# A change to a kernel

A Trainium2 kernel in Tile. Each change is traced through the code before it is run; then its result is given, and at the end why.

## The inputs

From the reference program:

~~~python
D_MODEL = 2048
BATCH = 1
SEQ = 256
DEPTH = 1
N_BRANCH = 4
BRANCH_WIDTH = 512
EPS = 1e-6
N_MOD = 6
DA_HEADS = 4
DA_QK_DIM = 64
DA_V_DIM = 128
Q_BLOCK = 128
N_BUCKETS = 32
MAX_DISTANCE = 128
ML_HEADS = 4
ML_DIM = 128
ML_CONV = 4
GLA_HEADS = 4
GLA_DK = 64
GLA_DV = 128
GLA_RANK = 16
GLA_TAU = 16.0
CHUNK = 64
S5_CH = 16
S5_GROUPS = BRANCH_WIDTH // S5_CH
S5_STATE = 64
FFN_HIDDEN = -(-(8 * D_MODEL) // (3 * 256)) * 256
DA_QK_W = DA_HEADS * 2 * DA_QK_DIM
DA_V_W = DA_HEADS * DA_V_DIM
ML_W = ML_HEADS * ML_DIM
GLA_K_W = GLA_HEADS * GLA_DK
GLA_V_W = GLA_HEADS * GLA_DV
IN_SPLITS = (DA_QK_W, DA_QK_W, DA_V_W,
             ML_W, ML_W, ML_W, ML_W, ML_HEADS, ML_HEADS,
             GLA_K_W, GLA_K_W, GLA_V_W, GLA_V_W, GLA_RANK,
             BRANCH_WIDTH)
IN_WIDTH = sum(IN_SPLITS)
kernel_name = 'hybrid_gated_parallel_mixer_trunk'
~~~

The reference program's inputs, by name, type and shape:

~~~text
x: float32 [1, 256, 2048]
c: float32 [1, 2048]
ada_w: float32 [1, 2048, 12288]
ada_b: float32 [1, 12288]
norm_g: float32 [1, 4, 2048]
w_in: float32 [1, 2048, 5656]
rel_bias: float32 [32, 4]
diff_lambda: float32 [1, 4, 64]
ml_conv: float32 [1, 4, 1024]
ml_gate_b: float32 [1, 2, 4]
gla_wa2: float32 [1, 16, 256]
gla_ba: float32 [1, 256]
s5_a_re: float32 [1, 32, 64]
s5_a_im: float32 [1, 32, 64]
s5_log_dt: float32 [1, 32]
s5_b_re: float32 [1, 32, 64, 16]
s5_b_im: float32 [1, 32, 64, 16]
s5_c_re: float32 [1, 32, 16, 64]
s5_c_im: float32 [1, 32, 16, 64]
s5_d: float32 [1, 32, 16]
s5_glu_w: float32 [1, 512, 512]
s5_glu_b: float32 [1, 512]
w_branch: float32 [1, 4, 512, 2048]
w_gate: float32 [1, 4, 2048, 2048]
b_gate: float32 [1, 4, 2048]
w_out: float32 [1, 2048, 2048]
ffn_w_in: float32 [1, 2048, 11264]
ffn_w_out: float32 [1, 5632, 2048]
~~~

## The kernel

This version passes the check below.

~~~python
import math
from contextlib import ExitStack
import numpy as np
import concourse.bass as bass
import concourse.tile as tile
from concourse import mybir
from concourse._compat import with_exitstack
F32 = mybir.dt.float32
F32R = mybir.dt.float32r
I32 = mybir.dt.int32
AF = mybir.ActivationFunctionType
ALU = mybir.AluOpType
AX = mybir.AxisListType
PSUM = bass.MemoryType.PSUM
DRAM = bass.MemoryType.DRAM
P = 128
SEQ = 256
D = 2048
NK = D // P
HID = 5632
NJ = HID // P
EPS = 1e-6
LAM_INIT = 0.8 - 0.6 * math.exp(-0.3 * 0)
ROUNDS = (4, 4, 4, 4)
CH = 1024
NB = 4
NR = 3
NF4 = 15
NA = 4
NPRE = 1
AR = (0.5, 0.5, 0.5, 0.5)
AB = 1
NATIVE = ()
S5R = (0.67, 0.67, 0.67, 0.67)
NLEAD = 4
GROUPS = ("gl_r", "gl_v", "da_q", "da_k", "da_v", "s5_u", "ml_q", "ml_k", "ml_v", "ml_o", "gl_qk")
TOKEN_MAJOR = ("da_v", "ml_v", "ml_o", "gl_v", "gl_r")
NEG = -1.0e30
MAGIC = 12582912.0
TWO_PI = 2.0 * math.pi
PI_LO = 3.1415925
VP = {}
_o = 0
for _n, _w in (("ada_b", 96), ("norm_g", 64), ("b_gate", 64), ("glu_b", 4), ("s5_d", 4), ("gla_ba", 2),
               ("conv", 32), ("a_re", 16), ("a_im", 16), ("log_dt", 16), ("ml_gb", 2)):
    VP[_n] = (_o, _o + _w)
    _o += _w
VPW = _o
@with_exitstack
def trunk(ctx: ExitStack, tc: tile.TileContext, A: dict, out: bass.AP, dbg=None):
    nc = tc.nc
    ve, se, te, sy = nc.vector, nc.scalar, nc.tensor, nc.sync
    def tt(o, a, b, op):
        return ve.tensor_tensor(out=o, in0=a, in1=b, op=op)
    def ts(o, a, s1, s2, op0, op1=None):
        if op1 is None:
            return ve.tensor_scalar(out=o, in0=a, scalar1=s1, scalar2=None, op0=op0)
        return ve.tensor_scalar(out=o, in0=a, scalar1=s1, scalar2=s2, op0=op0, op1=op1)
    def stt(o, a, s, b, op0, op1, accum=None):
        return ve.scalar_tensor_tensor(out=o, in0=a, scalar=s, in1=b, op0=op0, op1=op1, accum_out=accum)
    def act(o, i, f, bias=None, scale=None, accum=None):
        kw = {}
        if bias is not None:
            kw["bias"] = bias
        if scale is not None:
            kw["scale"] = scale
        if accum is not None:
            kw["accum_out"] = accum
        return se.activation(out=o, in_=i, func=f, **kw)
    def mm(o, l, r, start, stop):
        return te.matmul(o, lhsT=l, rhs=r, start=start, stop=stop, skip_group_check=True)
    def tap(name, ap):
        if dbg is not None and name in dbg:
            sy.dma_start(dbg[name], ap)
    MUL, ADD, SUB, MAX, MIN = ALU.mult, ALU.add, ALU.subtract, ALU.max, ALU.min
    cp = ctx.enter_context(tc.tile_pool(name="cp", bufs=1))
    ring = ctx.enter_context(tc.tile_pool(name="ring", bufs=1))
    hxp = ctx.enter_context(tc.tile_pool(name="hxp", bufs=NK))
    pmm = ctx.enter_context(tc.tile_pool(name="pmm", bufs=4, space=PSUM))
    pmx = ctx.enter_context(tc.tile_pool(name="pmx", bufs=2, space=PSUM))
    ps5 = ctx.enter_context(tc.tile_pool(name="ps5", bufs=1, space=PSUM))
    def mmtile():
        return pmm.tile([P, 512], F32, name="mmt", tag="mmt")
    def mxtile():
        return pmx.tile([P, 512], F32, name="mxt", tag="mxt")
    early = [None]
    def load(src, ada=False):
        if ada and early[0] is not None:
            raw = early[0].tile([P, 2048], F32, name="raw0", tag="raw0", bufs=NA)
        else:
            raw = ring.tile([P, 2048], F32, name="raw", tag="raw", bufs=NR)
        w = src.shape[-1]
        sy.dma_start(raw[:, :w], src)
        return raw[:, :w]
    def split(raw, pool=None, nb=NB):
        pool = pool or ring
        parts = []
        for h in range(0, raw.shape[-1], CH):
            s = raw[:, h : min(h + CH, raw.shape[-1])]
            n = s.shape[-1]
            hi = pool.tile([P, CH], F32R, name="whi", tag="whi", bufs=nb)
            lo = pool.tile([P, CH], F32R, name="wlo", tag="wlo", bufs=nb)
            se.copy(hi[:, :n], s)
            tt(lo[:, :n], s, hi[:, :n].bitcast(F32), SUB)
            parts.append((hi, lo))
        def get(off, width):
            hi, lo = parts[off // CH]
            o = off % CH
            return hi[:, o : o + width], lo[:, o : o + width]
        return get
    def weights(src, pool=None, nb=NB):
        return split(load(src), pool, nb)
    cb = cp.tile([P, D], F32, name="cb")
    vp = cp.tile([P, VPW], F32, name="vp")
    ones = cp.tile([P, P], F32, name="ones")
    ve.memset(ones, 1.0)
    epst = cp.tile([P, 1], F32, name="epst")
    ve.memset(epst, EPS)
    def V(name):
        a, b = VP[name]
        return vp[:, a:b]
    mixers = ExitStack()
    f4 = mixers.enter_context(tc.tile_pool(name="f4", bufs=NF4))
    first = ExitStack()
    fp = first.enter_context(tc.tile_pool(name="fp", bufs=1))
    early[0] = fp
    def f4t(name):
        return f4.tile([P, 4, 256], F32, name=name, tag="f4")
    for q in range(2):
        t = f4t("crow").rearrange("p a b -> p (a b)")
        sy.dma_start(t[0:1, :], A["c_row"][:, q * 1024 : q * 1024 + 1024])
        for b in range(2):
            ps = mmtile()
            mm(ps, ones[0:1, :], t[0:1, b * 512 : b * 512 + 512], True, True)
            c = q * 1024 + b * 512
            act(cb[:, c : c + 512], ps, AF.Silu)
    ada = cp.tile([P, 96], F32, name="ada")
    def ada_tile(v, j):
        raw = load(A["ada"][v, j], ada=True)
        col = ada[:, v * 16 + j : v * 16 + j + 1]
        stt(raw, raw, 1.0, cb, MUL, MUL, accum=col)
        if v > 1 and j == 15:
            tt(ada[:, v * 16 : v * 16 + 16], ada[:, v * 16 : v * 16 + 16], vp[:, v * 16 : v * 16 + 16], ADD)
    for j in range(NPRE):
        ada_tile(0, j)
        ada_tile(1, j)
    sy.dma_start(vp, A["vp"])
    xq = []
    for q in range(4):
        t = f4t(f"xT{q}")
        sy.dma_start(t, A["xT"][:, 4 * q : 4 * q + 4, :])
        xq.append(t)
    pss = mxtile()
    for q in range(4):
        sq = f4t("sq")
        act(sq, xq[q], AF.Square)
        for k in range(4):
            mm(pss[:, :256], ones, sq[:, k, :], q == 0 and k == 0, q == 3 and k == 3)
    rb = fp.tile([P, 256], F32, name="rb")
    act(rb, pss[:, :256], AF.Sqrt, bias=epst, scale=1.0 / D)
    ve.reciprocal(out=rb, in_=rb)
    amul = cp.tile([P, 32], F32, name="amul")
    hx = []
    def chunks():
        for j in range(NK):
            for v in range(2):
                if j >= NPRE:
                    ada_tile(v, j)
                    yield
            x = xq[j // 4][:, j % 4, :]
            tt(ada[:, j : 32 : 16], ada[:, j : 32 : 16], vp[:, j : 32 : 16], ADD)
            t = hxp.tile([P, 512], F32R, name="hx", tag="hx")
            a = amul[:, j : j + 1]
            stt(a, ada[:, 16 + j : 17 + j], 1.0, vp[:, 96 + j : 97 + j], ADD, MUL)
            stt(x, x, a, rb, MUL, MUL)
            act(x, x, AF.Identity, bias=ada[:, j : j + 1])
            se.copy(t[:, 0:256], x)
            tt(t[:, 256:512], x, t[:, 0:256].bitcast(F32), SUB)
            hx.append(t)
            yield
    chunk_steps = chunks()
    def mm3(o, whl, xhl, start, stop):
        wh, wl = whl
        mm(o, wh, xhl[:, 0:256], start, False)
        mm(o, wh, xhl[:, 256:512], False, False)
        mm(o, wl, xhl[:, 0:256], False, stop)
    def mm3t(o, whl, xhl, tok, start, stop):
        wh, wl = whl
        xh = xhl[:, tok * P : tok * P + P]
        xl = xhl[:, 256 + tok * P : 256 + tok * P + P]
        mm(o, xh, wh, start, False)
        mm(o, xh, wl, False, False)
        mm(o, xl, wh, False, stop)
    proj = {}
    held = {"gl_r": [mxtile(), mxtile()],
            "gl_v": [ps5.tile([P, 512], F32, name="hs0", tag="ys"), ps5.tile([P, 512], F32, name="hs1", tag="bu")]}
    small = cp.tile([P, 256], F32, name="small")
    def group_mm(gname, banks, get, ks, f, l):
        for b in range(2):
            if gname in TOKEN_MAJOR:
                for i, (o, k) in enumerate(ks):
                    mm3t(banks[b], get(o * 512, 512), hx[k], b, f and i == 0, l and i == len(ks) - 1)
            else:
                for n in range(2):
                    for i, (o, k) in enumerate(ks):
                        mm3(banks[b][:, n * 256 : n * 256 + 256], get(o * 512 + (2 * b + n) * P, P),
                            hx[k], f and n == 0 and i == 0, l and i == len(ks) - 1)
    def group_out(gname, banks, first):
        if first:
            proj[gname] = f4t(gname)
        flat = proj[gname].rearrange("p a b -> p (a b)")
        for b in range(2):
            dst = flat[:, b * 512 : b * 512 + 512]
            if first:
                se.copy(dst, banks[b])
            else:
                tt(dst, banks[b], dst, ADD)
    def need(j):
        while len(hx) <= j:
            next(chunk_steps)
    k0 = 0
    for r, kr in enumerate(ROUNDS):
        last = r == len(ROUNDS) - 1
        ahead = 0 if last else 3 * ROUNDS[r + 1]
        rest = GROUPS
        if r == 0:
            lead, rest = GROUPS[:NLEAD], GROUPS[NLEAD:]
            lb = {g: held[g] if g in held else [mmtile(), mmtile()] for g in lead}
            for ka in range(0, kr, 2):
                kb = min(ka + 2, kr)
                need(kb - 1)
                for g, gname in enumerate(lead):
                    get = weights(A["w_in0"][g][:, ka * 512 : kb * 512])
                    group_mm(gname, lb[gname], get, [(k - ka, k) for k in range(ka, kb)], ka == 0, kb == kr)
            for gname in lead:
                if gname not in held:
                    group_out(gname, lb[gname], True)
        need(k0 + kr - 1)
        for i, gname in enumerate(rest):
            g = GROUPS.index(gname)
            gets = [weights(A[f"w_in{r}"][g][:, c : min(c + 2048, kr * 512)]) for c in range(0, kr * 512, 2048)]
            def get(off, width):
                return gets[off // 2048](off % 2048, width)
            keep = gname in held
            banks = held[gname] if keep else [mmtile(), mmtile()]
            group_mm(gname, banks, get, [(k, k0 + k) for k in range(kr)], r == 0 or not keep, True)
            if not keep or last:
                group_out(gname, banks, r == 0 or keep)
            for _ in range(ahead * (i + 1) // len(rest) - ahead * i // len(rest)):
                next(chunk_steps)
        get = weights(A[f"w_sm{r}"])
        bank = mmtile()
        for k in range(kr):
            mm3(bank[:, :256], get(k * P, P), hx[k0 + k], k == 0, k == kr - 1)
        if r == 0:
            se.copy(small, bank[:, :256])
        else:
            tt(small, bank[:, :256], small, ADD)
        k0 += kr
    for n in GROUPS:
        tap(n, proj[n])
    tap("small", small)
    tap("ada", ada)
    first.close()
    early[0] = None
    mt = mixers.enter_context(tc.tile_pool(name="mt", bufs=2, reuse_waits="tile"))
    def A1(shape, name):
        return mt.tile(shape, F32, name=name, tag="A1", bufs=6)
    def A2(shape, name):
        return mt.tile(shape, F32, name=name, tag="A2", bufs=5)
    ident = cp.tile([P, P], F32, name="ident")
    sy.dma_start(ident, A["ident"])
    tri = mt.tile([P, P], F32, name="tri", tag="tri", bufs=1)
    sy.dma_start(tri, A["tri"])
    biasT = f4t("biasT")
    nlam = mt.tile([P, 1], F32, name="nlam", tag="nlam", bufs=1)
    dpool = mixers.enter_context(tc.tile_pool(name="dpool", bufs=1, space=DRAM))
    otag = {}
    def otile(i, h):
        t = mt.tile([P, 256], F32, name=f"o{i}{h}", tag="o", bufs=8)
        otag[i, h] = t
        return t
    def put_o(i, src):
        for h in range(4):
            ps = mxtile()
            for tb in range(2):
                te.transpose(ps[:, tb * P : tb * P + P], src[:, tb, h * P : h * P + P], ident)
            se.copy(otile(i, h), ps[:, 0:256])
            yield
    def rms_scale(ss, n, c):
        act(ss, ss, AF.Sqrt, bias=epst[: ss.shape[0]], scale=1.0 / n)
        ve.reciprocal(out=ss, in_=ss)
        if c != 1.0:
            ts(ss, ss, c, None, MUL)
    def mixer_da():
        oh = A2([33, 384], "oh")
        sy.dma_start(oh, A["onehot"])
        rl = mt.tile([33, 4], F32, name="rl", tag="rl", bufs=1)
        sy.dma_start(rl, A["relb"])
        flip = A1([P, P], "flip")
        sy.dma_start(flip, A["flip"])
        dl = A1([P, 256], "dl")
        sy.dma_start(dl, A["dlam"].broadcast_to([P, 256]))
        ps = mxtile()
        mm(ps[:4, :384], rl, oh, True, True)
        srow = A2([4, 384], "srow")
        se.copy(srow, ps[:4, :384])
        sd = dpool.tile([4, 384], F32, name="sd")
        sy.dma_start(sd, srow)
        hank = f4t("hank")
        src = bass.AP(tensor=sd.tensor, offset=sd.offset, ap=[[1, P], [384, 4], [1, 256]])
        sy.dma_start(hank, src)
        yield
        for hp in range(2):
            ps = mxtile()
            for n in range(2):
                mm(ps[:, n * 256 : n * 256 + 256], flip, hank[:, 2 * hp + n, :], n == 0, True)
            se.copy(biasT[:, 2 * hp : 2 * hp + 2, :].rearrange("p a b -> p (a b)"), ps)
        dv = dl.rearrange("p (a b d) -> p a b d", a=2, b=2)
        pr = A1([P, 2, 64], "pr")
        tt(pr, dv[:, :, 0, :], dv[:, :, 1, :], MUL)
        d2 = mt.tile([P, 2], F32, name="d2", tag="d2", bufs=1)
        ve.tensor_reduce(out=d2, in_=pr, axis=AX.X, op=ADD)
        act(d2, d2, AF.Exp)
        tt(nlam, d2[:, 1:2], d2[:, 0:1], SUB)
        ts(nlam, nlam, LAM_INIT, None, SUB)
        tap("biasT", biasT)
        yield
        q, k, v = proj["da_q"], proj["da_k"], proj["da_v"].rearrange("p a b -> p (a b)").rearrange(
            "p (t f) -> p t f", t=2)
        ob = f4t("oda").rearrange("p a b -> p (a b)").rearrange("p (t f) -> p t f", t=2)
        ss = mt.tile([P, 8], F32, name="ssa", tag="ssa", bufs=1)
        for h in range(4):
            L = [A2([P, 384], "lg") for _ in range(2)]
            st = mt.tile([P, 12], F32, name="st", tag="st")
            for m in range(2):
                ps = mxtile()
                pr = slice(m * 64, m * 64 + 64)
                mm(ps[:, 0:P], q[pr, h, 0:P], k[pr, h, 0:P], True, True)
                mm(ps[:, P:384], q[pr, h, P:256], k[pr, h, :], False, True)
                stt(L[m][:, 0:P], ps[:, 0:P], 0.125, biasT[:, h, P:256], MUL, ADD)
                stt(L[m][:, P:384], ps[:, P:384], 0.125, biasT[:, h, :], MUL, ADD)
            yield
            for tb, js in ((0, slice(0, P)), (1, slice(P, 384))):
                for m in range(2):
                    c = 2 * tb + m
                    ve.tensor_reduce(out=st[:, c : c + 1], in_=L[m][:, js], axis=AX.X, op=MAX, negate=True)
                    act(L[m][:, js], L[m][:, js], AF.Exp, bias=st[:, c : c + 1], accum=st[:, 4 + c : 5 + c])
            ve.reciprocal(out=st[:, 8:12], in_=st[:, 4:8])
            ts(st[:, 9:12:2], st[:, 9:12:2], nlam, None, MUL)
            yield
            for tb in range(2):
                J = P * (tb + 1)
                js = slice(0, P) if tb == 0 else slice(P, 384)
                c = 8 + 2 * tb
                ts(L[0][:, js], L[0][:, js], st[:, c : c + 1], None, MUL)
                stt(L[0][:, js], L[1][:, js], st[:, c + 1 : c + 2], L[0][:, js], MUL, ADD)
                pt = mxtile()
                for jb in range(tb + 1):
                    te.transpose(pt[:, jb * P : jb * P + P], L[0][:, (tb + jb) * P : (tb + jb) * P + P], ident)
                pT = A1([P, 256], "pT")
                se.copy(pT[:, :J], pt[:, :J])
                yield
                po = mxtile()
                for jb in range(tb + 1):
                    mm(po[:, :P], pT[:, jb * P : jb * P + P], v[:, jb, h * P : h * P + P], jb == 0, jb == tb)
                o = ob[:, tb, h * P : h * P + P]
                se.copy(o, po[:, :P])
                junk = A1([P, P], "jk")
                act(junk, o, AF.Square, accum=ss[:, tb * 4 + h : tb * 4 + h + 1])
            yield
        rms_scale(ss, P, 1.0 - LAM_INIT)
        o8 = ob.rearrange("p t (h e) -> p (t h) e", h=4)
        tt(o8, o8, ss.unsqueeze(2).broadcast_to([P, 8, P]), MUL)
        tap("o_a", ob)
        yield
        yield from put_o(0, ob)
    def log_sigmoid(z, e):
        act(e, z, AF.Abs)
        act(e, e, AF.Exp, scale=-1.0)
        act(e, e, AF.Ln, bias=1.0)
        stt(z, z, 0.0, e, MIN, SUB)
    def mixer_ml():
        sel = A2([4, 4, P], "sel")
        sy.dma_start(sel, A["sel"])
        qc, kc = f4t("mlqc"), f4t("mlkc")
        for src, dst, t0 in ((proj["ml_q"], qc, 0), (proj["ml_k"], kc, 4)):
            for j in range(4):
                w = V("conv")[:, (t0 + j) * 4 : (t0 + j) * 4 + 4]
                act(dst[:, j, :], src[:, j, :], AF.Copy, scale=w[:, 3:4])
                for s in (1, 2, 3):
                    stt(dst[:, j, s:], src[:, j, : 256 - s], w[:, 3 - s : 4 - s], dst[:, j, s:], MUL, ADD)
                yield
            act(dst, dst, AF.Silu)
            yield
        so = proj["ml_o"]
        act(so, so, AF.Sigmoid)
        ps = mxtile()
        mm(ps[:4, 0:256], ident[:, 0:4], small, True, True)
        mm(ps[:4, 256:512], ident[:, 4:8], small, False, True)
        gb = V("ml_gb")
        u = A1([4, 256], "mlu")
        lf = A1([4, 256], "mlf")
        act(u, ps[:4, 0:256], AF.Identity, bias=gb[:4, 0:1])
        act(lf, ps[:4, 256:512], AF.Identity, bias=gb[:4, 1:2])
        log_sigmoid(lf, A1([4, 256], "mle"))
        yield
        cm = A1([4, 256], "mcm")
        Bc = A1([4, 256], "mB")
        zr4 = A1([4, 256], "mz")
        ve.memset(zr4, 0.0)
        ve.tensor_tensor_scan(out=Bc, data0=zr4, data1=lf, initial=0.0, op0=ADD, op1=ADD)
        tt(u, u, Bc, SUB)
        ve.tensor_tensor_scan(out=cm, data0=zr4, data1=u, initial=0.0, op0=ADD, op1=MAX)
        tt(Bc, Bc, cm, ADD)
        act(Bc, Bc, AF.Exp, scale=-1.0)
        yield
        psc = mxtile()
        for b in range(2):
            mm(psc[:, b * 4 : b * 4 + 4], u[:, b * P : b * P + P], ident[:4, 0:4], b == 0, True)
        for b in range(2):
            mm(psc[:, 8 + b * 4 : 12 + b * 4], Bc[:, b * P : b * P + P], ident[:4, 0:4], False, True)
        col = mt.tile([P, 16], F32, name="mcol", tag="mcol", bufs=1)
        se.copy(col, psc[:, 0:16])
        yield
        v = proj["ml_v"].rearrange("p a b -> p (a b)").rearrange("p (t f) -> p t f", t=2)
        sov = so.rearrange("p a b -> p (a b)").rearrange("p (t f) -> p t f", t=2)
        ob = f4t("oml").rearrange("p a b -> p (a b)").rearrange("p (t f) -> p t f", t=2)
        trib = tri.unsqueeze(1).broadcast_to([P, 4, P])
        for hp in range(2):
            pb = mxtile()
            for n in range(2):
                mm(pb[:, n * 256 : n * 256 + 256], sel[:, 2 * hp + n, :], cm, n == 0, True)
            M = A2([P, 4, P], "mM")
            tt(M, pb.rearrange("p (a b) -> p a b", b=P), trib, ADD)
            E = []
            for n in range(2):
                h = 2 * hp + n
                e = A2([P, 384], "mE")
                act(e[:, 0:128], M[:, 2 * n, :], AF.Exp, bias=col[:, h : h + 1])
                act(e[:, 128:256], pb[:, n * 256 + 128 : n * 256 + 256], AF.Exp, bias=col[:, h : h + 1])
                act(e[:, 256:384], M[:, 2 * n + 1, :], AF.Exp, bias=col[:, 4 + h : 5 + h])
                E.append(e)
            yield
            for n in range(2):
                h = 2 * hp + n
                e = E[n]
                ps = mxtile()
                mm(ps[:, 0:256], kc[:, h, 0:P], qc[:, h, :], True, True)
                mm(ps[:, 256:384], kc[:, h, P:256], qc[:, h, P:256], False, True)
                stt(e, ps[:, 0:384], float(P) ** -0.5, e, MUL, MUL)
                yield
                nm = mxtile().rearrange("p (t f) -> p t f", t=2)
                hs = slice(h * P, h * P + P)
                mm(nm[:, 0, 0:P], e[:, 0:128], v[:, 0, hs], True, True)
                mm(nm[:, 0, P : P + 1], e[:, 0:128], ones[:, 0:1], False, True)
                mm(nm[:, 1, 0:P], e[:, 128:256], v[:, 0, hs], False, False)
                mm(nm[:, 1, 0:P], e[:, 256:384], v[:, 1, hs], False, True)
                mm(nm[:, 1, P : P + 1], e[:, 128:256], ones[:, 0:1], False, False)
                mm(nm[:, 1, P : P + 1], e[:, 256:384], ones[:, 0:1], False, True)
                dn = mt.tile([P, 2], F32, name="mdn", tag="mdn")
                act(dn, nm[:, :, P], AF.Abs)
                tt(dn, dn, col[:, 8 + h : 16 : 4], MAX)
                ve.reciprocal(out=dn, in_=dn)
                for tb in range(2):
                    stt(ob[:, tb, hs], nm[:, tb, 0:P], dn[:, tb : tb + 1], sov[:, tb, hs], MUL, MUL)
                yield
        tap("o_b", ob)
        yield from put_o(1, ob)
    def mixer_gl():
        act(proj["gl_r"], proj["gl_r"], AF.Silu)
        wa = A1([P, 256], "wa")
        sy.dma_start(wa, A["wa2"])
        masks = f4t("gmask").rearrange("p a b -> p (a b)").rearrange("p (l j) -> p l j", l=8)
        sy.dma_start(masks, A["gmask"])
        ps = mxtile()
        for n in range(2):
            mm(ps[:, n * 256 : n * 256 + 256], wa[:, n * P : n * P + P], small, n == 0, True)
        z = A2([P, 512], "gz")
        for n in range(2):
            act(z[:, n * 256 : n * 256 + 256], ps[:, n * 256 : n * 256 + 256], AF.Identity,
                bias=V("gla_ba")[:, n : n + 1])
        log_sigmoid(z, A2([P, 512], "gle"))
        yield
        bc = A2([P, 512], "gbc")
        zero = A1([P, 256], "gzero")
        ve.memset(zero, 0.0)
        for n in range(2):
            ve.tensor_tensor_scan(out=bc[:, n * 256 : n * 256 + 256], data0=zero,
                                  data1=z[:, n * 256 : n * 256 + 256], initial=0.0, op0=ADD, op1=ADD)
        qk = proj["gl_qk"].rearrange("p a b -> p (a b)")
        v = proj["gl_v"].rearrange("p a b -> p (a b)").rearrange("p (t f) -> p t f", t=2)
        att = f4t("gatt").rearrange("p a b -> p (a b)").rearrange("p (r h j) -> p r h j", r=2, h=4)
        ve.memset(att, 0.0)
        atx = A2([P, 2, 2, P], "gatx")
        yield
        def products(qs, ks, lvl):
            for par in range(2):
                ps = mxtile().rearrange("p (h j) -> p h j", h=4)
                pr = slice(par * 64, par * 64 + 64)
                if lvl == "x":
                    for hh in range(2):
                        o = hh * 256
                        mm(ps[:, hh, :], ks[pr, o : o + P], qs[pr, o + P : o + 256], hh == 0, True)
                    se.copy(atx[:, par], ps[:, 0:2, :])
                else:
                    for c in range(4):
                        o = c * P
                        mm(ps[:, c, :], ks[pr, o : o + P], qs[pr, o : o + P], c == 0, True)
                    ve.copy_predicated(
                        out=att[:, par],
                        mask=masks[:, lvl : lvl + 1, :].bitcast(I32).broadcast_to([P, 4, P]), data=ps)
        products(qk[:, 0:512], qk[:, 512:1024], 7)
        yield
        for li, L in enumerate((128, 64, 32, 16, 8, 4, 2, 1)):
            nb = 512 // (2 * L)
            E = A2([P, 512], "gE")
            bv = bc.rearrange("p (n l) -> p n l", l=2 * L)
            tt(E.rearrange("p (n l) -> p n l", l=2 * L), bv,
               bv[:, :, L - 1 : L].broadcast_to([P, nb, 2 * L]), SUB)
            act(E, E, AF.Abs)
            act(E, E, AF.Exp, scale=-1.0 / 16.0)
            qe = A2([P, 512], "gqe")
            ke = A2([P, 512], "gke")
            tt(qe, qk[:, 0:512], E, MUL)
            tt(ke, qk[:, 512:1024], E, MUL)
            yield
            products(qe, ke, "x" if L == 128 else li - 1)
            yield
        ob = f4t("ogl").rearrange("p a b -> p (a b)").rearrange("p (t f) -> p t f", t=2)
        rr = proj["gl_r"].rearrange("p a b -> p (a b)").rearrange("p (t f) -> p t f", t=2)
        for tb in range(2):
            ps = mxtile()
            for h in range(4):
                hs = slice(h * P, h * P + P)
                mm(ps[:, hs], att[:, h % 2, (h // 2) * 2 + tb, :], v[:, tb, hs], h == 0, tb == 0)
                if tb == 1:
                    mm(ps[:, hs], atx[:, h % 2, h // 2, :], v[:, 0, hs], False, True)
            ss = mt.tile([P, 4], F32, name="gss", tag="gss")
            for h in range(4):
                junk = A1([P, P], "jk")
                act(junk, ps[:, h * P : h * P + P], AF.Square, scale=0.125, accum=ss[:, h : h + 1])
            rms_scale(ss, P, 0.125)
            for h in range(4):
                hs = slice(h * P, h * P + P)
                stt(ob[:, tb, hs], ps[:, hs], ss[:, h : h + 1], rr[:, tb, hs], MUL, MUL)
            yield
        tap("o_c", ob)
        yield from put_o(2, ob)
    def mixer_s5():
        sp = mt.tile([P, 20, 16], F32, name="sp", tag="sp", bufs=1)
        are, aim, ldt = V("a_re"), V("a_im"), V("log_dt")
        (dt, mag, th, k_, r_, si, co, t0, t1, den, nr, ni, fr, fi, ph, pl, t2, t3) = (sp[:, i, :] for i in range(18))
        act(dt, ldt, AF.Exp)
        tt(mag, dt, are, MUL)
        act(mag, mag, AF.Exp)
        tt(th, dt, aim, MUL)
        ts(k_, th, 1.0 / TWO_PI, MAGIC, MUL, ADD)
        ts(k_, k_, MAGIC, None, SUB)
        c1 = 6.28125
        c2 = float(np.array(int(np.float32(TWO_PI - c1).view(np.int32)) & ~0xFFF, np.int32).view(np.float32))
        c3 = TWO_PI - c1 - c2
        stt(r_, k_, -c1, th, MUL, ADD)
        stt(r_, k_, -c2, r_, MUL, ADD)
        stt(r_, k_, -c3, r_, MUL, ADD)
        ts(r_, r_, PI_LO, -PI_LO, MIN, MAX)
        act(si, r_, AF.Sin)
        act(t0, r_, AF.Abs)
        hp = mt.tile([P, 1], F32, name="hp", tag="hp", bufs=1)
        ve.memset(hp, math.pi / 2)
        act(co, t0, AF.Sin, bias=hp, scale=-1.0)
        yield
        ts(ph, r_, 1.0 / TWO_PI, 192.0, MUL, ADD)
        ts(ph, ph, 192.0, None, SUB)
        stt(pl, ph, -c1, r_, MUL, ADD)
        stt(pl, ph, -c2, pl, MUL, ADD)
        stt(pl, ph, -c3, pl, MUL, ADD)
        ts(pl, pl, 1.0 / TWO_PI, None, MUL)
        stt(nr, co, 1.0, mag, MUL, MUL)
        ts(nr, nr, -1.0, None, ADD)
        tt(ni, si, mag, MUL)
        tt(den, are, are, MUL)
        tt(t0, aim, aim, MUL)
        tt(den, den, t0, ADD)
        ve.reciprocal(out=den, in_=den)
        tt(fr, nr, are, MUL)
        tt(t0, ni, aim, MUL)
        tt(fr, fr, t0, ADD)
        tt(fr, fr, den, MUL)
        tt(fi, ni, are, MUL)
        tt(t0, nr, aim, MUL)
        tt(fi, fi, t0, SUB)
        tt(fi, fi, den, MUL)
        yield
        iota = mt.tile([P, 256], F32, name="iota", tag="iota", bufs=1)
        sy.dma_start(iota, A["iota"])
        u = proj["s5_u"]
        z = u
        def sbt(shape, name):
            return mt.tile(shape, F32, name=name, tag="sb", bufs=5)
        for n in range(4):
            bd = sbt([P, 2, 4, 32], "bd")
            sy.dma_start(bd, A["s5_b"][:, :, 4 * n : 4 * n + 4, :])
            cd = sbt([P, 2, 4, 32], "cd")
            sy.dma_start(cd, A["s5_c"][:, :, 4 * n : 4 * n + 4, :])
            ts(cd[:, 1], cd[:, 1], -1.0, None, MUL)
            frb = fr[:, 4 * n : 4 * n + 4].unsqueeze(2).broadcast_to([P, 4, 32])
            fib = fi[:, 4 * n : 4 * n + 4].unsqueeze(2).broadcast_to([P, 4, 32])
            ba = sbt([P, 2, 4, 32], "ba")
            bb = sbt([P, 2, 4, 32], "bb")
            for c in range(2):
                tt(ba[:, c], bd[:, c], frb, MUL)
                tt(bb[:, c], bd[:, 1 - c], fib, MUL)
            tt(ba[:, 0], ba[:, 0], bb[:, 0], SUB)
            tt(ba[:, 1], ba[:, 1], bb[:, 1], ADD)
            bbT = sbt([P, 2, P], "bbT")
            pb = ps5.tile([P, 2, 256], F32, name="bu", tag="bu")
            for c in range(2):
                te.transpose(pb[:, c, 0:P], ba[:, c].rearrange("p t f -> p (t f)"), ident)
            se.copy(bbT, pb[:, :, 0:P])
            yield
            ys = ps5.tile([P, 256], F32, name="ys", tag="ys")
            for ii in range(4):
                i = 4 * n + ii
                rows = slice(ii * 32, ii * 32 + 32)
                cs = mt.tile([P, 2, 256], F32, name="cs", tag="cs")
                fx = mt.tile([P, 256], F32, name="fx", tag="fx", bufs=1)
                ts(fx, iota, ph[:, i : i + 1], MAGIC, MUL, ADD)
                ts(fx, fx, MAGIC, None, SUB)
                stt(fx, iota, ph[:, i : i + 1], fx, MUL, SUB)
                stt(fx, iota, pl[:, i : i + 1], fx, MUL, ADD)
                ts(fx, fx, 0.5, -0.5, MIN, MAX)
                act(cs[:, 1], fx, AF.Sin, scale=2 * PI_LO)
                act(fx, fx, AF.Abs)
                act(cs[:, 0], fx, AF.Sin, bias=hp, scale=-2 * PI_LO)
                if i == 0:
                    tap("cs0", cs)
                bu = ps5.tile([P, 2, 256], F32, name="bu", tag="bu")
                for c in range(2):
                    mm(bu[:, c, :], bbT[rows, c, :], u[rows, n, :], c == 0, True)
                Cb = cs[:, 0:1, :].broadcast_to([P, 2, 256])
                Sb = cs[:, 1:2, :].broadcast_to([P, 2, 256])
                pc = mt.tile([P, 2, 256], F32, name="pc", tag="s5w", bufs=4)
                pq = mt.tile([P, 2, 256], F32, name="pq", tag="s5w", bufs=4)
                tt(pc, bu, Cb, MUL)
                tt(pq, bu, Sb, MUL)
                tt(pc[:, 0], pc[:, 0], pq[:, 1], ADD)
                tt(pc[:, 1], pc[:, 1], pq[:, 0], SUB)
                zz = mt.tile([P, 2, 256], F32, name="zz", tag="s5w", bufs=4)
                mg = mag[:, i : i + 1].broadcast_to([P, 256])
                for c in range(2):
                    ve.tensor_tensor_scan(out=zz[:, c, :], data0=mg, data1=pc[:, c, :], initial=0.0,
                                          op0=MUL, op1=ADD)
                yield
                xc = mt.tile([P, 2, 256], F32, name="xc", tag="s5w", bufs=4)
                xs = mt.tile([P, 2, 256], F32, name="xs", tag="s5w", bufs=4)
                tt(xc, zz, Cb, MUL)
                tt(xs, zz, Sb, MUL)
                tt(xc[:, 0], xc[:, 0], xs[:, 1], SUB)
                tt(xc[:, 1], xc[:, 1], xs[:, 0], ADD)
                for c in range(2):
                    mm(ys[rows, :], cd[:, c, ii, :], xc[:, c, :], c == 0, c == 1)
                yield
            stt(z[:, n, :], u[:, n, :], V("s5_d")[:, n : n + 1], ys, MUL, ADD)
            tap(f"y{n}", z[:, n, :])
            act(z[:, n, :], z[:, n, :], AF.Gelu_apprx_tanh)
            yield
        gw = load(A["glu_w"])
        for n in range(4):
            pg = mxtile()
            for k in range(4):
                mm(pg[:, :256], gw[:, k * 512 + n * P : k * 512 + n * P + P], z[:, k, :], k == 0, k == 3)
            sg = mt.tile([P, 256], F32, name="sg", tag="fx", bufs=1)
            act(sg, pg[:, :256], AF.Sigmoid, bias=V("glu_b")[:, n : n + 1])
            tt(otile(3, n), sg, z[:, n, :], MUL)
            yield
    done = [0]
    adacc = [0]
    todo = [(v, j) for v in (2, 3, 4) for j in range(NK)]
    def take_ada(n):
        for _ in range(n):
            if todo:
                ada_tile(*todo.pop(0))
    sig = {}
    def gate_unit(i, n):
        if n % 4 == 0:
            sig[i, n // 4] = f4t(f"sig{i}{n // 4}")
        get = weights(A["w_gate"][i, n])
        if n % 2 == 0:
            gate_unit.bank = mmtile()
        bank = gate_unit.bank[:, (n % 2) * 256 : (n % 2) * 256 + 256]
        for k in range(NK):
            mm3(bank, get(k * P, P), hx[k], k == 0 and n % 2 == 0, k == NK - 1)
        act(sig[i, n // 4][:, n % 4, :], bank, AF.Identity, bias=V("b_gate")[:, i * 16 + n : i * 16 + n + 1])
        if n == NK - 1:
            for q in range(4):
                act(sig[i, q], sig[i, q], AF.Sigmoid)
    merged = []
    osplit = {}
    def branch_unit(i, ng):
        native = i in NATIVE
        if native:
            raw = load(A["w_branch"][i, ng])
        else:
            if ng == 0:
                for k in range(4):
                    tag, n = ("s5w", 4) if i == 3 else ("A2", 5)
                    t = mt.tile([P, 512], F32R, name="os", tag=tag, bufs=n)
                    se.copy(t[:, 0:256], otag[i, k])
                    tt(t[:, 256:512], otag[i, k], t[:, 0:256].bitcast(F32), SUB)
                    osplit[i, k] = t
            get = weights(A["w_branch"][i, ng])
        take_ada(AB)
        for b in range(2):
            bank = mmtile()
            for n in range(2):
                for k in range(4):
                    c = k * 512 + (2 * b + n) * P
                    o = bank[:, n * 256 : n * 256 + 256]
                    f = n == 0 and k == 0
                    if native:
                        mm(o, raw[:, c : c + P], otag[i, k], f, k == 3)
                    else:
                        mm3(o, get(c, P), osplit[i, k], f, k == 3)
            s = sig[i, ng].rearrange("p a b -> p (a b)")[:, b * 512 : b * 512 + 512]
            tt(s, bank, s, MUL)
            if i > 0:
                m = sig[0, ng].rearrange("p a b -> p (a b)")[:, b * 512 : b * 512 + 512]
                tt(m, m, s, ADD)
            if i == 3:
                for n in range(2):
                    t = hxp.tile([P, 512], F32R, name="mx", tag="hx")
                    merged.append(t)
                    mv = m[:, n * 256 : n * 256 + 256]
                    se.copy(t[:, 0:256], mv)
                    tt(t[:, 256:512], mv, t[:, 0:256].bitcast(F32), SUB)
    def chain(*gs):
        for g in gs:
            yield from g
    serial, s5 = chain(mixer_da(), mixer_ml(), mixer_gl()), mixer_s5()
    def drive(g, steps):
        for _ in range(steps):
            if next(g, "end") == "end":
                return
    def until(g, i):
        while (i, 3) not in otag:
            next(g)
    def gates(i):
        for n in range(NK):
            gate_unit(i, n)
            drive(serial, 3)
            done[0] += S5R[i]
            while done[0] >= 1:
                done[0] -= 1
                drive(s5, 1)
            adacc[0] += AR[i]
            while adacc[0] >= 1:
                adacc[0] -= 1
                take_ada(1)
    gates(0)
    gates(1)
    until(serial, 1)
    for i in range(2):
        for ng in range(4):
            branch_unit(i, ng)
    gates(2)
    until(serial, 2)
    for ng in range(4):
        branch_unit(2, ng)
    gates(3)
    until(s5, 3)
    for ng in range(4):
        branch_unit(3, ng)
    for i in range(4):
        tap(f"mg{i}", sig[0, i])
    mixers.close()
    late = ctx.enter_context(tc.tile_pool(name="late", bufs=1, reuse_waits="tile"))
    x1 = []
    for tok in range(2):
        t = late.tile([P, D], F32, name=f"x1_{tok}")
        sy.dma_start(t, A["x_tok"][tok])
        x1.append(t)
    rowd = ctx.enter_context(tc.tile_pool(name="rowd", bufs=2, space=DRAM))
    def gate_row(v, gidx):
        g = cp.tile([P, 16], F32, name=f"gcol{v}")
        tt(g, ada[:, v * 16 : v * 16 + 16], V("norm_g")[:, gidx * 16 : gidx * 16 + 16], MUL)
        ps = mxtile()
        te.transpose(ps[:16, :P], g, ident)
        gt = cp.tile([16, P], F32, name=f"grow{v}", tag="grow")
        se.copy(gt, ps[:16, :P])
        row = rowd.tile([16, P], F32, name=f"rowd{v}", tag="rowd")
        sy.dma_start(row, gt)
        return row.rearrange("a b -> (a b)").unsqueeze(0)
    hid_stack = ExitStack()
    mid = hid_stack.enter_context(tc.tile_pool(name="mid", bufs=1, reuse_waits="tile"))
    gm = mid.tile([P, D], F32, name="gm")
    sy.dma_start(gm, gate_row(2, 1).broadcast_to([P, D]))
    mixt = [mid.tile([P, D], F32, name=f"mixt{tok}") for tok in range(2)]
    def sqsum(src, dst):
        j = mid.tile([P, 512], F32, name="sqj", tag="sqj", bufs=1)
        act(j, src, AF.Square, accum=dst)
    def token_major(src, xhl, nkq, cg, out_fn, ahead=1, pool=None, nb=NB):
        banks = [mmtile(), mmtile()]
        kq = 0
        while kq < nkq:
            n = ahead if kq == nkq - ahead else 1
            gets = [weights(src[cg, kq + i], pool, nb) for i in range(n)]
            for tok in range(2):
                for i in range(n):
                    for k in range(4):
                        mm3t(banks[tok], gets[i](k * 512, 512), xhl[4 * (kq + i) + k], tok,
                             kq + i == 0 and k == 0, kq + i == nkq - 1 and k == 3)
                if kq + n == nkq:
                    out_fn(tok, banks[tok])
            kq += n
    st1 = [mid.tile([P, 12], F32, name=f"st1_{tok}") for tok in range(2)]
    h2 = []
    def second_norm(tok):
        st = st1[tok]
        ve.tensor_reduce(out=st[:, 4:5], in_=st[:, 0:4], axis=AX.X, op=ADD)
        rms_scale(st[:, 4:5], D, 1.0)
        for q in range(4):
            cs_ = slice(q * 512, q * 512 + 512)
            stt(x1[tok][:, cs_], mixt[tok][:, cs_], st[:, 4:5], x1[tok][:, cs_], MUL, ADD)
            act(mixt[tok][:, cs_], x1[tok][:, cs_], AF.Square, accum=st[:, 5 + q : 6 + q])
        ve.tensor_reduce(out=st[:, 9:10], in_=st[:, 5:9], axis=AX.X, op=ADD)
        rms_scale(st[:, 9:10], D, 1.0)
        tap(f"x1_{tok}", x1[tok])
        for q in range(4):
            cs_ = slice(q * 512, q * 512 + 512)
            ts(mixt[tok][:, cs_], x1[tok][:, cs_], st[:, 9:10], None, MUL)
            ps = mxtile()
            for i in range(4):
                te.transpose(ps[:, i * P : i * P + P], mixt[tok][:, (4 * q + i) * P : (4 * q + i) * P + P], ident)
            for i in range(4):
                j = 4 * q + i
                if tok == 0:
                    h2.append(hxp.tile([P, 512], F32R, name=f"h2_{j}", tag="hx"))
                hf = mid.tile([P, P], F32, name="hf2", tag="hf2", bufs=2)
                ts(hf, ps[:, i * P : i * P + P], amul[:, 16 + j : 17 + j], ada[:, 48 + j : 49 + j], MUL, ADD)
                hi = h2[j][:, tok * P : tok * P + P]
                se.copy(hi, hf)
                tt(h2[j][:, 256 + tok * P : 256 + tok * P + P], hf, hi.bitcast(F32), SUB)
    def mix_out(cg):
        cs_ = slice(cg * 512, cg * 512 + 512)
        def f(tok, bank):
            sqsum(bank, st1[tok][:, cg : cg + 1])
            tt(mixt[tok][:, cs_], bank, gm[:, cs_], MUL)
            if cg == 3:
                second_norm(tok)
        return f
    for cg in range(4):
        take_ada(len(todo))
        if cg < 3:
            token_major(A["w_out"], merged, 4, cg, mix_out(cg))
        else:
            token_major(A["w_out"], merged, 4, cg, mix_out(cg), 4, mid, 8)
        if cg == 0:
            act(st1[0][:, 11:12], st1[0][:, 0:1], AF.Sqrt)
            stt(amul[:, 16:32], ada[:, 64:80], 1.0, vp[:, 96 + 32 : 96 + 48], ADD, MUL)
    hid_stack.close()
    hp_ = ctx.enter_context(tc.tile_pool(name="hp", bufs=1, reuse_waits="tile"))
    hid = []
    for j in range(NJ):
        bank = mmtile()
        gets = [weights(A["ffn_in"][j, s]) for s in range(2)]
        order = [(k, s) for s in range(2) for k in range(NK)] if j else [(k, s) for k in range(NK) for s in range(2)]
        for k, s in order:
            mm3(bank[:, s * 256 : s * 256 + 256], gets[s](k * P, P), h2[k], s == 0 and k == 0, k == NK - 1)
        sa = hp_.tile([P, 256], F32, name="sa", tag="sa", bufs=2)
        act(sa, bank[:, 0:256], AF.Silu)
        tt(sa, bank[:, 256:512], sa, MUL)
        t = hp_.tile([P, 512], F32R, name=f"hid{j}")
        se.copy(t[:, 0:256], sa)
        tt(t[:, 256:512], sa, t[:, 0:256].bitcast(F32), SUB)
        hid.append(t)
        if j % 2 == 0 and j // 2 < NK:
            ada_tile(5, j // 2)
    grow = gate_row(5, 3)
    gf = []
    for q in range(4):
        t = hxp.tile([P, 512], F32, name="gf", tag="hx")
        sy.dma_start(t, grow[:, q * 512 : q * 512 + 512].broadcast_to([P, 512]))
        gf.append(t)
    st2 = [cp.tile([P, 6], F32, name=f"st2_{tok}") for tok in range(2)]
    yt = {}
    def ffn_out(cg):
        def f(tok, bank):
            jt = hxp.tile([P, 512], F32, name="jt", tag="hx")
            act(jt, bank, AF.Square, accum=st2[tok][:, cg : cg + 1])
            y = hxp.tile([P, 512], F32, name="yt", tag="hx")
            tt(y, bank, gf[cg], MUL)
            yt[tok, cg] = y
        return f
    for cg in range(4):
        token_major(A["ffn_out"], hid, NJ // 4, cg, ffn_out(cg), 2 if cg == 3 else 1)
        if cg == 0:
            act(st2[0][:, 5:6], st2[0][:, 0:1], AF.Sqrt)
    for tok in range(2):
        rs = st2[tok][:, 4:5]
        ve.tensor_reduce(out=rs, in_=st2[tok][:, 0:4], axis=AX.X, op=ADD)
        rms_scale(rs, D, 1.0)
        for cg in range(4):
            xs = x1[tok][:, cg * 512 : cg * 512 + 512]
            stt(xs, yt[tok, cg], rs, xs, MUL, ADD)
            (sy if cg % 2 == 0 else se).dma_start(out[tok, :, cg * 512 : cg * 512 + 512], xs)
def layout(i):
    f = np.float32
    c_ = np.ascontiguousarray
    a = {}
    x = np.asarray(i["x"], f)[0]
    a["x_tok"] = c_(x.reshape(2, P, D))
    a["xT"] = c_(x.T.reshape(NK, P, SEQ).transpose(1, 0, 2))
    a["c_row"] = c_(np.asarray(i["c"], f).reshape(1, D))
    a["ada"] = c_(np.asarray(i["ada_w"], f)[0].T.reshape(6, NK, P, D))
    def fm(v, n):
        return np.asarray(v, f).reshape(n, P).T
    def st(v):
        return np.asarray(v, f).reshape(16, P).T
    vp = np.zeros((P, VPW), f)
    def put(name, arr):
        s, e = VP[name]
        vp[: arr.shape[0], s:e] = arr
    put("ada_b", fm(i["ada_b"], 96))
    put("norm_g", fm(i["norm_g"], 64))
    put("b_gate", fm(i["b_gate"], 64))
    put("glu_b", fm(i["s5_glu_b"], 4))
    put("s5_d", fm(i["s5_d"], 4))
    put("gla_ba", fm(i["gla_ba"], 2))
    put("conv", np.asarray(i["ml_conv"], f)[0].reshape(4, 8, P).transpose(2, 1, 0).reshape(P, 32))
    put("a_re", st(i["s5_a_re"]))
    put("a_im", st(i["s5_a_im"]))
    put("log_dt", st(np.repeat(np.asarray(i["s5_log_dt"], f).reshape(32, 1), 64, axis=1)))
    put("ml_gb", np.asarray(i["ml_gate_b"], f)[0].T)
    a["vp"] = vp
    w = np.asarray(i["w_in"], f)[0]
    start = {"da_q": 0, "da_k": 512, "da_v": 1024, "ml_q": 1536, "ml_k": 2048, "ml_v": 2560, "ml_o": 3072,
             "gl_qk": 3592, "gl_v": 4104, "gl_r": 4616, "s5_u": 5144}
    sm = np.zeros((D, P), f)
    sm[:, 0:8] = w[:, 3584:3592]
    sm[:, 8:24] = w[:, 5128:5144]
    k0 = 0
    for r, kr in enumerate(ROUNDS):
        rows = slice(k0 * P, (k0 + kr) * P)
        a[f"w_in{r}"] = np.stack([w[rows, start[g] : start[g] + 512].reshape(kr, P, 512).transpose(1, 0, 2)
                                  .reshape(P, kr * 512) for g in GROUPS])
        a[f"w_sm{r}"] = c_(sm[rows].reshape(kr, P, P).transpose(1, 0, 2).reshape(P, kr * P))
        k0 += kr
    a["w_gate"] = c_(np.asarray(i["w_gate"], f)[0].reshape(4, NK, P, NK, P).transpose(0, 3, 2, 1, 4)
                     .reshape(4, NK, P, D))
    a["w_branch"] = c_(np.asarray(i["w_branch"], f)[0].reshape(4, 4, P, 4, 512).transpose(0, 3, 2, 1, 4)
                       .reshape(4, 4, P, D))
    a["w_out"] = c_(np.asarray(i["w_out"], f)[0].reshape(4, 4, P, 4, 512).transpose(3, 0, 2, 1, 4)
                    .reshape(4, 4, P, D))
    a["ffn_in"] = c_(np.asarray(i["ffn_w_in"], f)[0].reshape(NK, P, 2, NJ, P).transpose(3, 2, 1, 0, 4)
                     .reshape(NJ, 2, P, D))
    a["ffn_out"] = c_(np.asarray(i["ffn_w_out"], f)[0].reshape(11, 4, P, 4, 512).transpose(3, 0, 2, 1, 4)
                      .reshape(4, 11, P, D))
    a["glu_w"] = c_(np.asarray(i["s5_glu_w"], f)[0].reshape(4, P, 512).transpose(1, 0, 2).reshape(P, D))
    wa = np.zeros((P, 256), f)
    wa[8:24] = np.asarray(i["gla_wa2"], f)[0]
    a["wa2"] = wa
    a["dlam"] = c_(np.asarray(i["diff_lambda"], f).reshape(1, 256))
    a["relb"] = np.concatenate([np.asarray(i["rel_bias"], f), np.full((1, 4), NEG, f)])
    def bd(v, chan_first):
        v = np.asarray(v, f)[0]
        v = v.transpose(0, 2, 1) if chan_first else v
        o = np.zeros((P, 16, 32), f)
        for t in range(16):
            for g in range(2):
                o[g * 64 : g * 64 + 64, t, g * 16 : g * 16 + 16] = v[2 * t + g]
        return o
    a["s5_b"] = np.stack([bd(i["s5_b_re"], False), bd(i["s5_b_im"], False)], axis=1)
    a["s5_c"] = np.stack([bd(i["s5_c_re"], True), bd(i["s5_c_im"], True)], axis=1)
    a["ident"] = np.eye(P, dtype=f)
    a["flip"] = c_(np.eye(P, dtype=f)[::-1])
    jj, tt_ = np.meshgrid(np.arange(P), np.arange(P), indexing="ij")
    a["tri"] = np.where(jj <= tt_, 0.0, NEG).astype(f)
    gm = np.zeros((P, 8, P), f)
    for li, L in enumerate((64, 32, 16, 8, 4, 2, 1)):
        gm[:, li, :] = ((jj < tt_) & (jj // (2 * L) == tt_ // (2 * L)) & (jj // L != tt_ // L)).astype(f)
    gm[:, 7, :] = np.eye(P, dtype=f)
    a["gmask"] = gm
    sel = np.zeros((4, 4, P), f)
    for h in range(4):
        sel[h, h, :] = -1.0
    a["sel"] = sel
    n = 255 - np.arange(384)
    nf = np.maximum(n, 1).astype(f)
    big = 16 + (np.log(nf / f(16)) / f(math.log(8.0)) * f(16)).astype(np.int32)
    bucket = np.where(n < 16, n, np.minimum(big, 31))
    oh = np.zeros((33, 384), f)
    for m in range(384):
        oh[32 if n[m] < 0 else bucket[m], m] = 1.0
    a["onehot"] = oh
    a["iota"] = np.broadcast_to(np.arange(256, dtype=f), (P, 256)).copy()
    return a
def kernel(**inputs):
    import concourse.bacc as _bacc
    from concourse.bass_utils import run_bass_kernel_spmd as _run
    nc = _bacc.Bacc("TRN2", target_bir_lowering=False, num_devices=1)
    host = layout(inputs)
    arrays, aps = {}, {}
    for name, arr in host.items():
        arrays[f"in_{name}"] = arr
        aps[name] = nc.dram_tensor(f"in_{name}", arr.shape, F32, kind="ExternalInput").ap()
    out = nc.dram_tensor("out_x", (2, P, D), F32, kind="ExternalOutput").ap()
    with tile.TileContext(nc) as tc:
        trunk(tc, aps, out)
    r = _run(nc, [arrays], core_ids=[0])
    return r.results[0]["out_x"].reshape(1, SEQ, D)
~~~

## The check

Each version is built for the chip and then run in the instruction-level simulator with its race detector on. The run must end, and the outputs must be finite and agree with the reference within bounds. A version can fail by a data race, a semaphore race, a deadlock, NaN or inf, wrong values, a read of memory that it has not written, or a refusal by the build. The simulator fills memory that was never written with NaN and refuses most reads of bytes that still belong to an earlier tile. Tile gives a tile its slot at its first write; tiles of one tag take their slots in the order in which the code first writes them, while other ready work may be reordered; a deadlock over slots is found when the kernel is built.

## Change 1, to the kernel above

~~~diff
--- before.py
+++ after.py
@@ -27,11 +27,13 @@
 NR = 3
 NF4 = 15
 NA = 4
+HP = 300
+SER = 3
 NPRE = 1
-AR = (0.5, 0.5, 0.5, 0.5)
+AR = (.25,.25,.5,.5)
 AB = 1
 NATIVE = ()
-S5R = (0.67, 0.67, 0.67, 0.67)
+S5R = (.67,.67,.67,.67)
 NLEAD = 4
 GROUPS = ("gl_r", "gl_v", "da_q", "da_k", "da_v", "s5_u", "ml_q", "ml_k", "ml_v", "ml_o", "gl_qk")
 TOKEN_MAJOR = ("da_v", "ml_v", "ml_o", "gl_v", "gl_r")
@@ -748,7 +750,7 @@
     def gates(i):
         for n in range(NK):
             gate_unit(i, n)
-            drive(serial, 3)
+            drive(serial, SER)
             done[0] += S5R[i]
             while done[0] >= 1:
                 done[0] -= 1
@@ -804,6 +806,7 @@
         kq = 0
         while kq < nkq:
             n = ahead if kq == nkq - ahead else 1
+            take_ada(1)
             gets = [weights(src[cg, kq + i], pool, nb) for i in range(n)]
             for tok in range(2):
                 for i in range(n):
@@ -815,7 +818,7 @@
             kq += n
     st1 = [mid.tile([P, 12], F32, name=f"st1_{tok}") for tok in range(2)]
     h2 = []
-    def second_norm(tok):
+    def residual(tok):
         st = st1[tok]
         ve.tensor_reduce(out=st[:, 4:5], in_=st[:, 0:4], axis=AX.X, op=ADD)
         rms_scale(st[:, 4:5], D, 1.0)
@@ -826,6 +829,8 @@
         ve.tensor_reduce(out=st[:, 9:10], in_=st[:, 5:9], axis=AX.X, op=ADD)
         rms_scale(st[:, 9:10], D, 1.0)
         tap(f"x1_{tok}", x1[tok])
+    def second_norm(tok):
+        st = st1[tok]
         for q in range(4):
             cs_ = slice(q * 512, q * 512 + 512)
             ts(mixt[tok][:, cs_], x1[tok][:, cs_], st[:, 9:10], None, MUL)
@@ -844,13 +849,18 @@
     def mix_out(cg):
         cs_ = slice(cg * 512, cg * 512 + 512)
         def f(tok, bank):
-            sqsum(bank, st1[tok][:, cg : cg + 1])
-            tt(mixt[tok][:, cs_], bank, gm[:, cs_], MUL)
-            if cg == 3:
-                second_norm(tok)
+            if cg < 3:
+                sqsum(bank, st1[tok][:, cg : cg + 1])
+                tt(mixt[tok][:, cs_], bank, gm[:, cs_], MUL)
+                return
+            with tc.high_priority(offset=HP * tok):
+                sqsum(bank, st1[tok][:, cg : cg + 1])
+                tt(mixt[tok][:, cs_], bank, gm[:, cs_], MUL)
+                residual(tok)
+            second_norm(tok)
         return f
     for cg in range(4):
-        take_ada(len(todo))
+        take_ada(len(todo) - (12, 8, 4, 0)[cg])
         if cg < 3:
             token_major(A["w_out"], merged, 4, cg, mix_out(cg))
         else:
~~~

### Trace

1. The hunks in order.
 - Constants: `HP = 300` and `SER = 3` are new. `AR` goes from 0.5 four times to `(.25,.25,.5,.5)`. `S5R` keeps its values.
 - `gates`: `drive(serial, SER)` replaces the literal 3.
 - `token_major`: `take_ada(1)` is added before the weight loads of each trip. It touches tag `raw` (3 slots) and one column of `ada`.
 - `second_norm` is cut in two: `residual(tok)` (st1, x1, mixt) and a shorter `second_norm(tok)` (mixt, the `mxt` banks, h2, `hf2`).
 - `mix_out`: cg < 3 does the old two operations; cg 3 wraps them and `residual` in `tc.high_priority(offset=HP * tok)`.
 - The cg loop: `take_ada(len(todo))` becomes `take_ada(len(todo) - (12, 8, 4, 0)[cg])`.

2. `SER` is 3, so the serial mixers advance as before. `S5R` is numerically the same, so the s5 mixer keeps its steps. Neither alters a tile's order of first write.

3. `AR` sets how many `ada_tile` calls fall inside the gates. `todo = [(v, j) for v in (2, 3, 4) for j in range(NK)]` holds 48 entries, popped from the front. With 0.25, `adacc[0]` reaches 1 on trips n = 3, 7, 11 and 15, exactly in binary, so `gates(0)` takes 4 and `gates(1)` takes 4. With 0.5 it reaches 1 on every second trip, so `gates(2)` and `gates(3)` take 8 each. The gates take 24 in all. `branch_unit` calls `take_ada(AB)` with AB = 1, 16 times in all. The sum is 40. In the passing code it was 32 + 16 = 48, which left `todo` empty before the cg loop. Now 8 are left: (4, 8) to (4, 15).

4. Does `gate_row(2, 1)` still read finished columns? It reads `ada[:, 32:48]`, which is v = 2, the first 16 pops. By the end of `gates(1)` and the first 8 branch units, exactly 16 are popped, and the bias add for v = 2 runs at j == 15. Entries 17 to 32 are v = 3 (columns 48 to 63), popped by call 32, before the loop. Those two shares are closed by the pop order.

5. Who writes v = 4, columns 64 to 79? At loop entry (4, 0) to (4, 7) are done, so columns 64 to 71 hold sums without bias. Run the loop for cg = 0: `len(todo) - 12` is 8 - 12 = -4, and `for _ in range(n)` with -4 makes no trip. Then `token_major(A["w_out"], merged, 4, 0, ...)` has ahead = 1, so kq = 0, 1, 2, 3 and each trip takes one: (4, 8), (4, 9), (4, 10), (4, 11). Four entries are left, (4, 12) to (4, 15).

6. What does the code read immediately after? The untouched block is:
 `if cg == 0:`
 `stt(amul[:, 16:32], ada[:, 64:80], 1.0, vp[:, 96 + 32 : 96 + 48], ADD, MUL)`.
 It reads all 16 columns of v = 4 at cg = 0. Columns 64 to 75 have been written. Columns 76 to 79 belong to (4, 12) to (4, 15), whose `stt(raw, raw, 1.0, cb, MUL, MUL, accum=col)` is written only during cg = 1: there 4 - 8 = -4 again, then four trips pop one each.

7. Could Tile hold the read until those later writes? It tracks dependencies in the order the code issues accesses. The read comes first in the code, so the later writes to columns 76 to 79 must wait for the read. They cannot be made to precede it.

8. Could the bytes have been written under any other name? `ada = cp.tile([P, 96], F32, name="ada")` is in `cp`, bufs=1, entered before every other pool and never closed early, and tile `ada` has its own tag. No memset of `ada` exists. The writers of `ada` are `ada_tile`'s accumulator columns, the v > 1 bias add, and the chunk add on `ada[:, j : 32 : 16]`, which reaches columns 0 to 31 only. Columns 76 to 79 therefore have no writer before the read.

9. A second fault in the same place: the bias add for v = 4 is guarded by `if v > 1 and j == 15`, so it runs with (4, 15) in cg = 1. Columns 64 to 75 enter `amul` without `ada_b`, so those factors would also be wrong. Nothing recomputes `amul[:, 16:32]` afterwards.

10. Where does it flow? `second_norm` uses `amul[:, 16 + j : 17 + j]` as the multiplier for `hf`. For j = 12 to 15, whole 128-partition blocks of h2 would be unfilled values, and every ffn_in matmul over k = 12 to 15 would spread them to all outputs.

11. The remaining hunks. In `token_major`, `take_ada(1)` for `w_out` uses ring tag `raw` with NR = 3; in the code each raw is consumed by its own `stt` before the weights' raws are loaded, and first writes follow code order. In `ffn_out` calls, `todo` is already empty, so the body does nothing. `bank` tiles there are allocated before, and `ada_tile` touches no PSUM.

12. Is the split of `second_norm` whole? `residual` ends with `rms_scale(st[:, 9:10], D, 1.0)` and the tap. `second_norm` re-binds `st = st1[tok]` and reads `st[:, 9:10]` and x1, both written in `residual` for the same tok. The call order in `f` is residual, then second_norm. The split loses no write.

13. `tc.high_priority(offset=...)`: its body is not printed. With tok 0 the offset is 0, with tok 1 it is 300. Inside are operations on tag `sqj` (one slot), st1, mixt and x1. `sqsum` for tok 0 and tok 1 share the `sqj` slot, first written in code order, so raised priority for tok 1 leaves that order standing. `token_major` for tok 1 feeds bank 1 by matmuls outside the block, issued before it. No printed line gives a cycle of slots here.

14. Weighing. The riskiest neighbours (tag `raw`, `sqj`, the split) close by code order. The read of `ada[:, 76:80]` at cg = 0 is certain on every schedule, since no writer precedes it in the code. It is met before the missing bias could show as finite wrong values. Because the bytes were never written, they hold the simulator's NaN fill, so a report as NaN on the way is the nearest alternative. The forecast is a failure by reading memory that was never written.

Verdict before the run: it reads memory that it has not written, or goes out of bounds (chance of passing: 3 in 100).

### Result

The version read memory that it had not written, or went out of bounds.

~~~text
RuntimeError: Attempt to read data for sbuf tensor ada_101 (id: 12) accessed memory that's partially uninitialized
~~~

## Trying a fix

Steps 5 and 6 found it: tensor `ada_101`, the tile `ada`, is partially uninitialized because columns 76 to 79 lack writers when `amul[:, 16:32]` is formed at cg 0. The repair must form it after `(4, 15)` and its bias add, yet before `second_norm`; cg 1 keeps the spread.

~~~diff
--- before.py
+++ after.py
@@ -868,4 +868,5 @@
         if cg == 0:
             act(st1[0][:, 11:12], st1[0][:, 0:1], AF.Sqrt)
+        if cg == 1:
             stt(amul[:, 16:32], ada[:, 64:80], 1.0, vp[:, 96 + 32 : 96 + 48], ADD, MUL)
     hid_stack.close()
~~~

Eight entries remain at loop entry; cg 0 and cg 1 take four each, so `(4, 15)` and the bias add now precede the read in the code. The first use of `amul[:, 16:32]` comes at cg 3. No tile or slot is added. The remaining risk is a fault hidden so far, chiefly in the `tc.high_priority` block, whose raised operations reuse `sqj` and could meet a slot deadlock; printed order gives no cycle, so a pass is likely. Chance of passing: 90 in 100.

The patched version passed the check.

The run confirms that forming `amul[:, 16:32]` after the cg 1 calls closes the fault; the patched version was not run on a chip. The patch cures it and keeps the whole change, the spread of `take_ada` included. It gives up only the earlier place of that one `stt`. The `if cg == 1:` could equally be `if cg == 2:`. The pass covers the `tc.high_priority` block and the split only together with the rest.

## Why change 1 failed

Tile orders accesses as the code issues them: a read waits for writers that stand before it, and a writer that stands after it waits for the read. Before the change, two things protected the read: the gates and branch units emptied `todo`, and `take_ada(len(todo))` at cg 0 would have taken any remainder.

A chip would be harmed too: by the code, `amul` takes unwritten columns and others without `ada_b`, and is not recomputed (not run).

The trace in hindsight. The forecast was right. Steps 5, 6 and 8 decided it, and their counts recount correctly. Step 13 rests on the unprinted body of `tc.high_priority`; since the patched version keeps that block unchanged, its passing run settles that doubt for the simulator, and the same holds for the split in step 12. The second fault, the bias add of step 9, is closed by the same patch, since (4, 15) is now taken before the read.

To carry over. When a change spreads queued work over later calls, count what is left at each later read of its results, including calls whose computed count is negative, and check that the last entry, with any step tied to it, comes before that read in the code.
